# A change to a kernel

A Trainium2 kernel in raw Bass. Each change is traced through the code before it is run; then its result is given, and at the end why.

## The inputs

From the reference program:

~~~python
D_MODEL = 1024
BATCH = 1
SEQ = 256
DEPTH = 2
N_MIXERS = 2
N_CONV_LAYERS = (DEPTH + 1) // 2
N_ATTN_LAYERS = DEPTH // 2
D_FF = 2816
CONV_WIDTH = 31
DIFF_HEAD_DIM = 64
N_DIFF_HEADS = D_MODEL // (2 * DIFF_HEAD_DIM)
Q_BLOCK = 128
EPS = 1e-6
kernel_name = "hybrid_conformer_conv_diff_attn_macaron"
_drawn_inputs = setup_inputs
def setup_inputs(seed: int = 0) -> dict:
    key = jax.random.key(seed)
    ks = jax.random.split(key, 24)
    D, F, W, H, d = D_MODEL, D_FF, CONV_WIDTH, N_DIFF_HEADS, DIFF_HEAD_DIM
    NC, NA = N_CONV_LAYERS, N_ATTN_LAYERS
    nrm = lambda k, shape, s: jax.random.normal(k, shape, jnp.float32) * s
    gain = lambda k, shape: 1.0 + nrm(k, shape, 0.02)
    return {
        "x": nrm(ks[0], (BATCH, SEQ, D), 1.0),
        "ffn_norm": gain(ks[1], (DEPTH, 2, D)),
        "ffn_w_in": nrm(ks[2], (DEPTH, 2, D, 2 * F), D ** -0.5),
        "ffn_w_out": nrm(ks[3], (DEPTH, 2, F, D), F ** -0.5),
        "mix_norm": gain(ks[4], (DEPTH, D)),
        "conv_w_in": nrm(ks[5], (NC, D, 2 * D), D ** -0.5),
        "conv_b_in": nrm(ks[6], (NC, 2 * D), 0.02),
        "conv_dw": nrm(ks[7], (NC, W, D), W ** -0.5),
        "conv_dw_b": nrm(ks[8], (NC, D), 0.02),
        "conv_ln_g": gain(ks[9], (NC, D)),
        "conv_ln_b": nrm(ks[10], (NC, D), 0.02),
        "conv_w_out": nrm(ks[11], (NC, D, D), D ** -0.5),
        "conv_b_out": nrm(ks[12], (NC, D), 0.02),
        "attn_w_qkv": nrm(ks[13], (NA, D, 3 * D), D ** -0.5),
        "attn_q_norm": gain(ks[14], (NA, d)),
        "attn_k_norm": gain(ks[15], (NA, d)),
        "attn_lq1": nrm(ks[16], (NA, d), 0.1),
        "attn_lk1": nrm(ks[17], (NA, d), 0.1),
        "attn_lq2": nrm(ks[18], (NA, d), 0.1),
        "attn_lk2": nrm(ks[19], (NA, d), 0.1),
        "attn_subln_g": gain(ks[20], (NA, 2 * d)),
        "attn_w_out": nrm(ks[21], (NA, D, D), D ** -0.5),
    }
def setup_inputs(seed=0):
    import zlib
    import numpy as np
    out = dict(_drawn_inputs(seed))
    spreads = {}
    factors = {'ffn_norm': 3.373,
     'mix_norm': 2.917,
     'conv_b_in': 3.73,
     'conv_ln_g': 3.484,
     'conv_ln_b': 3.742,
     'attn_q_norm': 7.459,
     'attn_k_norm': 7.827,
     'attn_subln_g': 6.488}
    for name, (base, spread) in spreads.items():
        noise = np.random.default_rng([zlib.crc32(name.encode()), seed]).standard_normal(out[name].shape)
        drawn = base * np.exp(spread * noise) if base else spread * noise
        out[name] = __import__('jax').numpy.asarray(drawn.astype(out[name].dtype))
    for name, factor in factors.items():
        out[name] = (out[name] * factor).astype(out[name].dtype)
    return out
~~~

## The kernel

This version passes the check below. Parts that the changes do not touch are left out, as marked.

~~~python
import math
from contextlib import ExitStack
import numpy as np
import concourse.bass as bass
from concourse import mybir
ALU = mybir.AluOpType
ACT = mybir.ActivationFunctionType
F32 = mybir.dt.float32
F32R = mybir.dt.float32r
AX_X = mybir.AxisListType.X
P = 128
D = 1024
T = 256
TT = T // P
KT = D // P
F = 2816
W = 31
PAD = W - 1
H = 8
DH = 64
EPS = 1e-6
DEPTH = 2
LAMBDA_INIT = 0.8 - 0.6 * math.exp(-0.3 * 1)
HUGE = 3e38
FAR = 1e36
CH = 256
FCH = F // CH
BANK = 512
UNIT = 2048
HALF = UNIT // 2
RAW = 3
RING = 6
AHEAD = 4
MIX = 7552
VK = 3
ROWS = W + 3
PC = 64
GROUPS = (D - VK * P) // PC
SHIFTS = 16
LAG = SHIFTS - 1
HALVES = 2 * GROUPS
HALF_COLS = SHIFTS * PC
DIAG_RING = 4
STAGES = [("ffn", 0, 0, FCH), ("conv", 0, 0, 2 * D // BANK), ("ffn", 0, 1, FCH),
          ("ffn", 1, 0, FCH), ("attn", 1, 0, 3 * D // BANK), ("ffn", 1, 1, FCH)]
SECOND = {"ffn": FCH, "conv": KT // 2, "attn": KT // 2}
UNIT0, CHUNK0, OUT0, FFN0 = [], [], [], []
_u = _c = _o = _f = 0
for _kind, _, _, _chunks in STAGES:
# ... lines 50 to 57 left out
UNITS = _u
CONV, ATTN = 1, 4
POWERS = [("turn", 0, 0), ("turn", 1, 0), ("ln", 0, 0), ("turn", 2, 0), ("turn", 3, 0), ("turn", 4, 0)] \
    + [("qk", m, t) for m in range(4) for t in range(TT)] \
    + [("out", g, t) for g in range(2) for t in range(TT)] + [("turn", 5, 0)]
POWER_AT = {key: n for n, key in enumerate(POWERS)}
GROUP = 4
QKV_CHUNKS = [0, 2, 4, 1, 3, 5]
Q_OR_K = [0, 1, 3, 4]
STEPS = H * TT
EARLY = 4
TAPS_DONE = [VK * W - EARLY - 2, VK * W - EARLY - 1, VK * W]
def trunk(nc, x, ffn_norm, mix_norm, conv_b_in, conv_b_out,
          attn_q_norm, attn_k_norm, attn_lq1, attn_lk1, attn_lq2, attn_lk2, attn_subln_g,
          shape_consts, conv_table, conv_diags, units, out):
    with ExitStack() as ctx:
        def sb(name, shape, dt=F32):
            return ctx.enter_context(nc.sbuf_tensor(name, shape, dt))
        def sem(name):
            return ctx.enter_context(nc.semaphore(name))
        raw = [sb(f"raw{i}", [P, UNIT]) for i in range(RAW)]
        w_hi = [sb(f"w_hi{i}", [P, UNIT], F32R) for i in range(RING)]
        w_lo = [sb(f"w_lo{i}", [P, UNIT], F32R) for i in range(RING)]
        xs = sb("xs", [P, TT, D])
        xg = sb("xg", [P, TT, D])
        gain = sb("gain", [P, 2, D])
        a_hi = sb("a_hi", [P, KT, T], F32R)
        a_lo = sb("a_lo", [P, KT, T], F32R)
        h_hi = sb("h_hi", [P, 2, 2, T], F32R)
        h_lo = sb("h_lo", [P, 2, 2, T], F32R)
        hs = sb("hs", [P, 2, TT, CH])
        hid, sil = hs[:, 0, :, :], hs[:, 1, :, :]
        consts = sb("consts", [P, P + 2 * P])
        ident = consts[:, 0:P]
        dist = consts[:, P:3 * P]
        ss = sb("ss", [P, 6, TT, 2])
        rstd = sb("rstd", [P, 6, TT])
        msq = sb("msq", [P, 6, TT])
# ... lines 96 to 99 left out
        acc = ctx.enter_context(nc.psum_tensor("acc", [P, 4, BANK], F32))
        pg = ctx.enter_context(nc.psum_tensor("pg", [P, 2, BANK], F32))
        pt = ctx.enter_context(nc.psum_tensor("pt", [P, 2, BANK], F32))
# ... lines 103 to 110 left out
        cv = mix[:, at:at + KT * T].rearrange("p (k n) -> p k n", k=KT)
# ... lines 112 to 127 left out
        at += 1
        assert at <= MIX
        b_in = xg
        at = 0
        qT = mix[:, at:at + H * T].rearrange("p (h n) -> p h n", h=H)
        at += H * T
        kT = mix[:, at:at + H * T].rearrange("p (h n) -> p h n", h=H)
# ... lines 135 to 159 left out
        raw_ready = [sem(f"raw_ready{i}") for i in range(RAW)]
        hi_done = sem("hi_done")
        lo_done = sem("lo_done")
        unit_begun = sem("unit_begun")
        x_loaded = [sem(f"x_loaded{t}") for t in range(TT)]
        consts_loaded = sem("consts_loaded")
        gain0_loaded = sem("gain0_loaded")
        gain_loaded = [sem("gain_loaded0"), sem("gain_loaded1")]
        x_ready = sem("x_ready")
        xg_ready = sem("xg_ready")
        turned = sem("turned")
        a_hi_done = sem("a_hi_done")
        a_lo_done = sem("a_lo_done")
# ... lines 173 to 178 left out
        chunk_out = sem("chunk_out")
        hid_turned = sem("hid_turned")
        h_hi_done = sem("h_hi_done")
# ... lines 182 to 225 left out
        block = ctx.enter_context(nc.Block())
        def sums(g):
            return acc[:, 2 + g % 2, 0:P]
        def by_parity(j):
            return (pg, pt)[j // 2][:, j % 2, :].rearrange("p (i n) -> p i n", i=2)
        @block.sync
        def _(sp):
            def load(n):
                if n >= RAW:
                    sp.wait_ge(lo_done, 2 * (n - RAW + 1))
                sp.dma_start(raw[n % RAW][:, :], units[n]).then_inc(raw_ready[n % RAW], 16)
            for t in range(TT):
                sp.dma_start(xs[:, t, :], x[0, t * P:(t + 1) * P, :]).then_inc(x_loaded[t], 16)
            for n in range(UNITS):
                load(n)
            for half in range(2):
                for t in range(TT):
                    sp.wait_ge(x_ready, 4 * 5 + 2 * half + t + 1)
                    sp.dma_start(out[0, t * P:(t + 1) * P, half * BANK:(half + 1) * BANK],
                                 xs[:, t, half * BANK:(half + 1) * BANK]).then_inc(out_stored, 16)
            sp.wait_ge(out_stored, 16 * 4)
        @block.gpsimd
        def _(pool):
            gains = [ffn_norm[0, 0], mix_norm[0], ffn_norm[0, 1], ffn_norm[1, 0], mix_norm[1], ffn_norm[1, 1]]
            def load_gain(n):
                pool.dma_start(gain[:, n % 2, :], gains[n].partition_broadcast(P)).then_inc(gain_loaded[n % 2], 16)
# ... lines 252 to 259 left out
            for n, (kind, a, t) in enumerate(POWERS):
# ... lines 261 to 268 left out
                pool.wait_ge(mean_done, n + 1)
                nc.gpsimd.tensor_tensor(dst, src, exponent[:, 0:src.shape[-1]], ALU.pow).then_inc(power_done, 1)
                if kind == "turn" and a == 0:
                    pool.wait_ge(hi_done, 2 * 8)
                    load_gain(1)
                    pool.dma_start(table, conv_table).then_inc(table_loaded, 16)
                    pool.dma_start(b_out, conv_b_out[0].partition_broadcast(P)).then_inc(b_out_loaded, 16)
                if kind == "turn" and a < 4:
                    pool.wait_ge(xg_ready, 4 * (a + 1))
                    load_gain(a + 2)
                if kind == "turn" and a == 0:
                    for h in range(DIAG_RING):
# ... lines 281 to 295 left out
        def _(pe):
            def unit_ready(n, i=0):
                pe.wait_ge(lo_done, 2 * (n + 1) + i * 2 * RING)
# ... lines 299 to 307 left out
                    if ends is not None:
                        mm.then_inc(ends, 1)
            def first_unit(n, part, banks, hooks={}, i=0, norm=None):
                if n:
                    unit_ready(n, i)
                else:
                    pe.wait_ge(lo_done, 1)
                hi, lo = w_hi[n % RING], w_lo[n % RING]
                pieces = [(k, t) for k in range(4) for t in range(TT)]
                if norm is not None:
                    pieces.sort(key=lambda piece: piece[1])
                for j, (k, t) in enumerate(pieces):
                    if j in hooks:
                        hooks[j]()
                    if norm is not None and k == 0:
                        pe.wait_ge(a_lo_done, 4 * norm + 2 * part + t + 1)
                    if n == 0 and j == 2:
                        unit_ready(n)
                    kt = 4 * part + k
                    cols = slice(k * BANK, (k + 1) * BANK)
                    tok = slice(t * P, (t + 1) * P)
                    end = kt == KT - 1
                    products([banks[t]], a_hi[:, kt, tok], a_lo[:, kt, tok], [(hi[:, cols], lo[:, cols])],
                             kt == 0, end, j == 0, chunk_done if end else None)
            def second_unit(s, n, left, first, last, hooks={}, i=0, by_tile=False):
                unit_ready(n, i)
                hi, lo = w_hi[n % RING], w_lo[n % RING]
                def part(k, t, halves, end, begins):
                    s_hi, s_lo = left(k)
                    tok = slice(t * P, (t + 1) * P)
                    moves = [(hi[:, k * D + h * BANK:k * D + (h + 1) * BANK],
                              lo[:, k * D + h * BANK:k * D + (h + 1) * BANK]) for h in halves]
                    products([acc[:, 2 * t + h, :] for h in halves], s_hi[:, tok], s_lo[:, tok], moves,
                             first and k == 0, end, begins, acc_done if end else None)
                if last:
                    for h in range(2):
                        for t in range(TT):
                            if h == t == 1 and s + 1 < len(STAGES):
                                turn(s + 1, 0, 0)
                            for k in range(2):
                                part(k, t, (h,), k == 1, h == t == k == 0)
                else:
                    pieces = [(k, t) for k in range(2) for t in range(TT)]
                    if by_tile:
                        pieces.sort(key=lambda piece: piece[1])
                    for j, (k, t) in enumerate(pieces):
                        if j in hooks:
                            hooks[j]()
                        part(k, t, (0, 1), False, j == 0)
            def turn(r, half, t):
                pe.wait_ge(xg_ready, 4 * r + 2 * half + t + 1)
                if half:
                    pe.wait_ge(a_lo_done, 4 * r + t + 1)
                for k in range(4):
                    mm = pe.transpose(pt[:, t, k * P:(k + 1) * P],
                                      xg[:, t, half * BANK + k * P:half * BANK + (k + 1) * P], ident)
                mm.then_inc(turned, 1)
            def enter(s, banks):
                turn(s, 0, 1)
                first_unit(UNIT0[s], 0, banks, {5: lambda: turn(s, 1, 0), 6: lambda: turn(s, 1, 1)}, norm=s)
                first_unit(UNIT0[s] + 1, 1, banks, norm=s)
            def ffn(s):
                f, u, o0 = FFN0[s], UNIT0[s], OUT0[s]
                banks = [pg[:, t, :] for t in range(TT)]
                banks0 = [acc[:, 2 * t, :] for t in range(TT)]
                def turn_hidden(c, i=0):
                    pe.wait_ge(chunk_out, 2 * (o0 + c + 1) + i * 4)
                    for k in range(2):
                        for t in range(TT):
                            mm = pe.transpose(pt[:, 0, (2 * k + t) * P:(2 * k + t + 1) * P],
                                              hid[:, t, k * P:(k + 1) * P], ident)
                    mm.then_inc(hid_turned, 1)
                def hidden_ready(c, i=0):
                    pe.wait_ge(h_lo_done, FCH * f + c + 1 + i * 2)
                def left(slot):
                    return lambda k: (h_hi[:, slot, k, :], h_lo[:, slot, k, :])
                enter(s, banks0)
                def chunk(c, b, i, first):
                    if c > 1:
                        pe.wait_ge(chunk_out, 2 * (o0 + c) + i * 4)
                    n = u + 2 + 3 * (c - 1)
                    first_unit(n, 0, banks, {4: lambda: turn_hidden(c - 1, 0)} if first else {}, i)
                    first_unit(n + 1, 1, banks, {}, i)
                    hidden_ready(c - 1, i)
                    second_unit(s, n + 2, left((c - 1) % 2), first, False, {2: lambda: turn_hidden(c, i)}, i)
                chunk(1, 1, 0, True)
                chunk(2, 0, 0, False)
                with pe.Fori(0, (FCH - 3) // 2) as i:
                    chunk(3, 1, i, False)
                    chunk(4, 0, i, False)
                hidden_ready(FCH - 1)
                second_unit(s, u + 32, left((FCH - 1) % 2), False, True)
            def a_left(w):
                return lambda k: (a_hi[:, 2 * w + k, :], a_lo[:, 2 * w + k, :])
# ... lines 402 to 478 left out
            def attn(s):
# ... lines 480 to 580 left out
                second_unit(s, u + 14, a_left(2), False, False,
                            {1: lambda: turn_o(1, 1), 2: lambda: pe.wait_ge(o_lo_done, 4)}, by_tile=True)
                second_unit(s, u + 15, a_left(3), False, True)
            pe.wait_ge(consts_loaded, 16)
            turn(0, 0, 0)
            for s, (kind, _, _, _) in enumerate(STAGES):
                {"ffn": ffn, "conv": conv, "attn": attn}[kind](s)
        @block.scalar
        def _(act):
            def round_half(n, half, i=0):
                if half == 0:
                    act.wait_ge(raw_ready[n % RAW], 16 * (n // RAW + 1) + i * (16 * RING // RAW))
                    if n >= RING:
                        act.wait_ge(unit_begun, n - RING + 2 + i * RING)
                cols = slice(half * HALF, (half + 1) * HALF)
                nc.scalar.copy(w_hi[n % RING][:, cols], raw[n % RAW][:, cols]).then_inc(hi_done, 1)
            def tick(n, i=0, mid=None):
                if n + AHEAD < UNITS:
                    round_half(n + AHEAD, 0, i)
                if mid is not None:
                    mid()
                if n + AHEAD < UNITS:
                    round_half(n + AHEAD, 1, i)
            def turn(r, half, t):
                act.wait_ge(turned, 4 * r + 2 * half + t + 1)
                nc.scalar.copy(a_hi[:, 4 * half:4 * half + 4, t * P:(t + 1) * P],
                               pt[:, t, :].rearrange("p (k n) -> p k n", k=4)).then_inc(a_hi_done, 1)
            def square(r, half, t):
                if r == 0:
                    act.wait_ge(x_loaded[t], 16)
                else:
                    act.wait_ge(x_ready, 4 * (r - 1) + 2 * half + t + 1)
                if 4 * r + 2 * half + t >= 2:
                    act.wait_ge(ss_done, 4 * r + 2 * half + t - 1)
                nc.scalar.activation(junk[:, t, :], xs[:, t, half * BANK:(half + 1) * BANK], ACT.Square,
                                     accum_out=ss[:, r, t, half:half + 1]).then_inc(ss_done, 1)
            def enter(s):
                n = UNIT0[s] + AHEAD
                for half in range(2):
                    for t in range(TT):
                        turn(s, half, t)
                    for t in range(TT):
                        square(s, half, t)
                    round_half(n, half)
            def ffn(s):
                f, u, c0 = FFN0[s], UNIT0[s], CHUNK0[s]
                def gate(c, i=0):
                    for t in range(TT):
                        act.wait_ge(chunk_done, 2 * (c0 + c) + t + 1 + i * 4)
                        src = pg[:, t, 0:CH] if c else acc[:, 2 * t, 0:CH]
                        nc.scalar.activation(sil[:, t, :], src, ACT.Silu,
                                             scale=rstd[:, s, t:t + 1]).then_inc(silu_done, 1)
                def hidden(c, i=0):
                    act.wait_ge(hid_turned, FCH * f + c + 1 + i * 2)
                    nc.scalar.copy(h_hi[:, c % 2, :, :].rearrange("p k n -> p (k n)"), pt[:, 0, :]).then_inc(h_hi_done, 1)
                if s == 0:
                    for half in range(2):
                        for t in range(TT):
                            square(s, half, t)
                    for t in range(TT):
                        turn(s, 0, t)
                    for n in range(3):
                        round_half(n, 0)
                        round_half(n, 1)
                    for t in range(TT):
                        turn(s, 1, t)
                    round_half(3, 0)
                    round_half(3, 1)
                    tick(u)
                else:
                    enter(s)
                if s:
                    tick(u + 1)
                act.wait_ge(power_done, POWER_AT["turn", s, 0] + 1)
                gate(0)
                if s == 0:
                    tick(u + 1)
                tick(u + 2, 0, lambda: hidden(0))
                def chunk(c, i, skip_first):
                    n = u + 2 + 3 * (c - 1)
                    if not skip_first:
                        tick(n, i)
                    tick(n + 1, i)
                    gate(c, i)
                    tick(n + 2, i, lambda: hidden(c, i))
                chunk(1, 0, True)
                chunk(2, 0, False)
                peel = s == len(STAGES) - 1
                with act.Fori(0, (FCH - 3) // 2 - peel) as i:
                    chunk(3, i, False)
                    chunk(4, i, False)
                if peel:
                    chunk(FCH - 2, 0, False)
                    chunk(FCH - 1, 0, False)
                tick(u + 32)
            def conv(s):
                u, c0 = UNIT0[s], CHUNK0[s]
# ... lines 678 to 731 left out
            def attn(s):
# ... lines 733 to 757 left out
                def set_bias(h):
                    if h >= 2:
                        act.wait_ge(mx_done, 2 * h - 2)
                    nc.scalar.activation(bias[:, h % 2, :], dist, ACT.Copy, scale=-2.0 ** (-8.0 * (h + 1) / H)).then_inc(bias_set, 1)
# ... lines 762 to 797 left out
                tick(u + 1)
                act.wait_ge(lam_sum, 1)
                nc.scalar.activation(lsum, lsum, ACT.Exp).then_inc(lam_exp, 1)
                set_bias(0)
                set_bias(1)
                tick(u + 2)
                act.wait_ge(power_done, POWER_AT["turn", s, 0] + 1)
                take(0)
                tick(u + 3)
# ... lines 807 to 861 left out
                round_o(1, 1)
                tick(u + 14)
                tick(u + 15)
            act.dma_start(gain[:, 0, :], ffn_norm[0, 0].partition_broadcast(P)).then_inc(gain0_loaded, 16)
            act.dma_start(consts[:, :], shape_consts).then_inc(consts_loaded, 16)
            for s, (kind, _, _, _) in enumerate(STAGES):
                {"ffn": ffn, "conv": conv, "attn": attn}[kind](s)
        @block.vector
        def _(dve):
# ... lines 871 to 875 left out
            def power_ready(*key):
                dve.wait_ge(power_done, POWER_AT[key] + 1)
            def rest_half(n, half, i=0):
                dve.wait_ge(hi_done, 2 * n + half + 1 + i * 2 * RING)
                cols = slice(half * HALF, (half + 1) * HALF)
                nc.vector.tensor_tensor(w_lo[n % RING][:, cols], raw[n % RAW][:, cols],
                                        w_hi[n % RING][:, cols].bitcast(F32), ALU.subtract).then_inc(lo_done, 1)
            def tick(n, i=0, mid=None):
                if n + AHEAD < UNITS:
                    rest_half(n + AHEAD, 0, i)
                if mid is not None:
                    mid()
                if n + AHEAD < UNITS:
                    rest_half(n + AHEAD, 1, i)
            def update(r, half, t, scale):
                cols = slice(half * BANK, (half + 1) * BANK)
                dve.wait_ge(acc_done, 4 * (r - 1) + 2 * half + t + 1)
                nc.vector.scalar_tensor_tensor(out=xs[:, t, cols], in0=acc[:, 2 * t + half, :], scalar=scale,
                                               in1=xs[:, t, cols], op0=ALU.mult, op1=ALU.add).then_inc(x_ready, 1)
            def times_gain(r, half, t):
                cols = slice(half * BANK, (half + 1) * BANK)
                if r:
                    dve.wait_ge(x_ready, 4 * (r - 1) + 2 * half + t + 1)
                    dve.wait_ge(gain_loaded[r % 2], 16 * ((r + 1) // 2))
                else:
                    dve.wait_ge(x_loaded[t], 16)
                    dve.wait_ge(gain0_loaded, 16)
                nc.vector.tensor_tensor(xg[:, t, cols], xs[:, t, cols], gain[:, r % 2, cols], ALU.mult).then_inc(xg_ready, 1)
            def turn_rest(r, half, t):
                dve.wait_ge(a_hi_done, 4 * r + 2 * half + t + 1)
                dst = (slice(None), slice(4 * half, 4 * half + 4), slice(t * P, (t + 1) * P))
                nc.vector.tensor_tensor(a_lo[dst], pt[:, t, :].rearrange("p (k n) -> p k n", k=4),
                                        a_hi[dst].bitcast(F32), ALU.subtract).then_inc(a_lo_done, 1)
            def token_factors(r):
                dve.wait_ge(ss_done, 4 * (r + 1))
                link(nc.vector.tensor_tensor(msq[:, r, :], ss[:, r, :, 0], ss[:, r, :, 1], ALU.add))
                nc.vector.tensor_scalar(msq[:, r, :], msq[:, r, :], 1.0 / D, EPS, ALU.mult, ALU.add).then_inc(mean_done, 1)
            def enter(s, scale):
                if s == 0:
                    for half in range(2):
                        for t in range(TT):
                            times_gain(s, half, t)
                    for t in range(TT):
                        turn_rest(s, 0, t)
                    for n in range(3):
                        rest_half(n, 0)
                        rest_half(n, 1)
                    for t in range(TT):
                        turn_rest(s, 1, t)
                    token_factors(s)
                    rest_half(3, 0)
                    rest_half(3, 1)
# ... lines 928 to 940 left out
                token_factors(s)
                rest_half(n, 1)
            def ffn(s):
                f, u, c0 = FFN0[s], UNIT0[s], CHUNK0[s]
                def gated(c, i=0):
                    for t in range(TT):
                        dve.wait_ge(silu_done, 2 * (FCH * f + c) + t + 1 + i * 4)
                        src = pg[:, t, CH:2 * CH] if c else acc[:, 2 * t, CH:2 * CH]
                        nc.vector.scalar_tensor_tensor(out=hid[:, t, :], in0=src,
                                                       scalar=rstd[:, s, t:t + 1], in1=sil[:, t, :],
                                                       op0=ALU.mult, op1=ALU.mult).then_inc(chunk_out, 1)
                def hidden(c, i=0):
                    dve.wait_ge(h_hi_done, FCH * f + c + 1 + i * 2)
                    nc.vector.tensor_tensor(h_lo[:, c % 2, :, :].rearrange("p k n -> p (k n)"), pt[:, 0, :],
                                            h_hi[:, c % 2, :, :].rearrange("p k n -> p (k n)").bitcast(F32),
                                            ALU.subtract).then_inc(h_lo_done, 1)
                if s:
                    tick(u + 1)
                power_ready("turn", s, 0)
                gated(0)
                if s == 0:
                    tick(u + 1)
                tick(u + 2, 0, lambda: hidden(0))
                def chunk(c, i, skip_first):
                    n = u + 2 + 3 * (c - 1)
                    if not skip_first:
                        tick(n, i)
                    tick(n + 1, i)
                    gated(c, i)
                    tick(n + 2, i, lambda: hidden(c, i))
                chunk(1, 0, True)
                chunk(2, 0, False)
                peel = s == len(STAGES) - 1
                with dve.Fori(0, (FCH - 3) // 2 - peel) as i:
                    chunk(3, i, False)
                    chunk(4, i, False)
                if peel:
                    chunk(FCH - 2, 0, False)
                    chunk(FCH - 1, 0, False)
                tick(u + 32)
            def conv(s):
                u, c0 = UNIT0[s], CHUNK0[s]
# ... lines 983 to 1185 left out
NAMES = ["x", "ffn_norm", "mix_norm", "conv_b_in", "conv_b_out", "attn_q_norm", "attn_k_norm", "attn_lq1",
# ... lines 1187 to 1195 left out
    for s, (kind, layer, which, chunks) in enumerate(STAGES):
# ... lines 1197 to 1220 left out
def kernel(**inputs):
# ... lines 1222 to 1224 left out
    arrays, args = {}, []
    for name in NAMES:
        a = np.ascontiguousarray(inputs[name])
        arrays[f"in_{name}"] = a
        args.append(nc.dram_tensor(f"in_{name}", a.shape, mybir.dt.from_np(a.dtype), kind="ExternalInput").ap())
    away = np.arange(P)[:, None] + P - np.arange(2 * P)[None, :]
    consts = np.concatenate([np.eye(P), np.where(away < 0, FAR, away)], axis=1).astype(np.float32)
    arrays["in_consts"] = consts
    args.append(nc.dram_tensor("in_consts", consts.shape, F32, kind="ExternalInput").ap())
    table, spread = conv_layouts(*(np.asarray(inputs[n])[0] for n in ("conv_dw", "conv_dw_b", "conv_ln_g", "conv_ln_b")))
    for name, a in (("in_conv_table", table), ("in_conv_diags", spread)):
        arrays[name] = a
        args.append(nc.dram_tensor(name, a.shape, mybir.dt.from_np(a.dtype), kind="ExternalInput").ap())
# ... lines 1238 to 1240 left out
    args.append(nc.dram_tensor("in_units", a.shape, F32, kind="ExternalInput").ap())
    y = nc.dram_tensor("out_y", (1, T, D), F32, kind="ExternalOutput").ap()
# ... lines 1243 to 1245 left out
~~~

## The check

Each version is built for the chip and then run in the instruction-level simulator with its race detector on. The run must end, and the outputs must be finite and agree with the reference within bounds. A version can fail by a data race, a semaphore race, a deadlock, NaN or inf, wrong values, a read of memory that it has not written, or a refusal by the build. The simulator fills memory that was never written with NaN and refuses most reads of bytes that still belong to an earlier tile.

## Change 1, to the kernel above

~~~diff
--- before.py
+++ after.py
@@ -31,6 +31,8 @@
 RAW = 3
 RING = 6
 AHEAD = 4
+PIECED = 2
+WARM = (7, 4)
 MIX = 7552
 VK = 3
 ROWS = W + 3
@@ -69,7 +71,7 @@
 TAPS_DONE = [VK * W - EARLY - 2, VK * W - EARLY - 1, VK * W]
 def trunk(nc, x, ffn_norm, mix_norm, conv_b_in, conv_b_out,
           attn_q_norm, attn_k_norm, attn_lq1, attn_lk1, attn_lq2, attn_lk2, attn_subln_g,
-          shape_consts, conv_table, conv_diags, units, out):
+          shape_first, shape_dist, conv_table, conv_diags, units, out):
     with ExitStack() as ctx:
         def sb(name, shape, dt=F32):
             return ctx.enter_context(nc.sbuf_tensor(name, shape, dt))
@@ -87,9 +89,10 @@
         h_lo = sb("h_lo", [P, 2, 2, T], F32R)
         hs = sb("hs", [P, 2, TT, CH])
         hid, sil = hs[:, 0, :, :], hs[:, 1, :, :]
-        consts = sb("consts", [P, P + 2 * P])
-        ident = consts[:, 0:P]
-        dist = consts[:, P:3 * P]
+        first = sb("first", [P, P + KT])
+        ident = first[:, 0:P]
+        gain0 = first[:, P:P + KT]
+        dist = sb("dist", [P, 2 * P])[:, :]
         ss = sb("ss", [P, 6, TT, 2])
         rstd = sb("rstd", [P, 6, TT])
         msq = sb("msq", [P, 6, TT])
@@ -128,6 +131,7 @@
         at += 1
         assert at <= MIX
         b_in = xg
+        hT = cv[:, 0:2, :]
         at = 0
         qT = mix[:, at:at + H * T].rearrange("p (h n) -> p h n", h=H)
         at += H * T
@@ -161,9 +165,15 @@
         hi_done = sem("hi_done")
         lo_done = sem("lo_done")
         unit_begun = sem("unit_begun")
-        x_loaded = [sem(f"x_loaded{t}") for t in range(TT)]
-        consts_loaded = sem("consts_loaded")
-        gain0_loaded = sem("gain0_loaded")
+        x_loaded = [[sem(f"x_loaded{half}{t}") for t in range(TT)] for half in range(2)]
+        first_loaded = sem("first_loaded")
+        dist_loaded = sem("dist_loaded")
+        warm_set = sem("warm_set")
+        quarter_ready = [[sem(f"quarter_ready{n}{k}") for k in range(4)] for n in range(PIECED)]
+        even_hi_done = sem("even_hi_done")
+        even_lo_done = sem("even_lo_done")
+        tile_hi_done = sem("tile_hi_done")
+        tile_lo_done = sem("tile_lo_done")
         gain_loaded = [sem("gain_loaded0"), sem("gain_loaded1")]
         x_ready = sem("x_ready")
         xg_ready = sem("xg_ready")
@@ -226,6 +236,11 @@
         block = ctx.enter_context(nc.Block())
         def sums(g):
             return acc[:, 2 + g % 2, 0:P]
+        def first_turn(block, k):
+            if block == 0:
+                return (pt[:, 0, 0:P], pt[:, 1, 0:P], acc[:, 1, 0:P], acc[:, 3, 0:P])[k]
+            cols = slice(k % 2 * P, (k % 2 + 1) * P)
+            return (pg[:, k // 2, cols], pt[:, k // 2, cols], acc[:, 1 + k // 2 * 2, cols])[block - 1]
         def by_parity(j):
             return (pg, pt)[j // 2][:, j % 2, :].rearrange("p (i n) -> p i n", i=2)
         @block.sync
@@ -234,9 +249,23 @@
                 if n >= RAW:
                     sp.wait_ge(lo_done, 2 * (n - RAW + 1))
                 sp.dma_start(raw[n % RAW][:, :], units[n]).then_inc(raw_ready[n % RAW], 16)
-            for t in range(TT):
-                sp.dma_start(xs[:, t, :], x[0, t * P:(t + 1) * P, :]).then_inc(x_loaded[t], 16)
-            for n in range(UNITS):
+            def load_quarter(n, k):
+                cols = slice(k * BANK, (k + 1) * BANK)
+                sp.dma_start(raw[n][:, cols], units[n][:, cols]).then_inc(quarter_ready[n][k], 16)
+            def load_x(half, t):
+                cols = slice(half * BANK, (half + 1) * BANK)
+                sp.dma_start(xs[:, t, cols], x[0, t * P:(t + 1) * P, cols]).then_inc(x_loaded[half][t], 16)
+            load_x(0, 0)
+            load_quarter(0, 0)
+            load_quarter(0, 1)
+            load_x(0, 1)
+            load_quarter(0, 2)
+            load_quarter(0, 3)
+            load_x(1, 0)
+            load_x(1, 1)
+            for k in range(4):
+                load_quarter(1, k)
+            for n in range(PIECED, UNITS):
                 load(n)
             for half in range(2):
                 for t in range(TT):
@@ -271,10 +300,12 @@
                 if kind == "turn" and a == 0:
                     pool.wait_ge(hi_done, 2 * 8)
                     load_gain(1)
+                    pool.dma_start(dist[:, :], shape_dist).then_inc(dist_loaded, 16)
                     pool.dma_start(table, conv_table).then_inc(table_loaded, 16)
                     pool.dma_start(b_out, conv_b_out[0].partition_broadcast(P)).then_inc(b_out_loaded, 16)
                 if kind == "turn" and a < 4:
-                    pool.wait_ge(xg_ready, 4 * (a + 1))
+                    if a:
+                        pool.wait_ge(xg_ready, 4 * a)
                     load_gain(a + 2)
                 if kind == "turn" and a == 0:
                     for h in range(DIAG_RING):
@@ -308,21 +339,30 @@
                     if ends is not None:
                         mm.then_inc(ends, 1)
             def first_unit(n, part, banks, hooks={}, i=0, norm=None):
-                if n:
+                early = norm == 0
+                if n >= 4:
                     unit_ready(n, i)
-                else:
-                    pe.wait_ge(lo_done, 1)
                 hi, lo = w_hi[n % RING], w_lo[n % RING]
                 pieces = [(k, t) for k in range(4) for t in range(TT)]
-                if norm is not None:
+                if early:
+                    pieces.sort(key=lambda piece: (piece[0] // 2, piece[1]))
+                elif norm is not None:
                     pieces.sort(key=lambda piece: piece[1])
                 for j, (k, t) in enumerate(pieces):
                     if j in hooks:
                         hooks[j]()
-                    if norm is not None and k == 0:
+                    if early:
+                        block = 2 * part + t
+                        if k == 3:
+                            pe.wait_ge(a_lo_done, block + 1)
+                        else:
+                            pe.wait_ge(tile_lo_done, 3 * block + k + 1)
+                    elif norm is not None and k == 0:
                         pe.wait_ge(a_lo_done, 4 * norm + 2 * part + t + 1)
-                    if n == 0 and j == 2:
-                        unit_ready(n)
+                    if early and k % 2 == 0:
+                        pe.wait_ge(even_lo_done, 2 * n + k // 2 + 1)
+                    elif n < 4:
+                        pe.wait_ge(lo_done, 2 * n + k // 2 + 1)
                     kt = 4 * part + k
                     cols = slice(k * BANK, (k + 1) * BANK)
                     tok = slice(t * P, (t + 1) * P)
@@ -355,14 +395,26 @@
                             hooks[j]()
                         part(k, t, (0, 1), False, j == 0)
             def turn(r, half, t):
-                pe.wait_ge(xg_ready, 4 * r + 2 * half + t + 1)
+                if r:
+                    pe.wait_ge(xg_ready, 4 * (r - 1) + 2 * half + t + 1)
+                else:
+                    pe.wait_ge(x_loaded[half][t], 16)
                 if half:
                     pe.wait_ge(a_lo_done, 4 * r + t + 1)
                 for k in range(4):
-                    mm = pe.transpose(pt[:, t, k * P:(k + 1) * P],
-                                      xg[:, t, half * BANK + k * P:half * BANK + (k + 1) * P], ident)
+                    mm = pe.transpose(pt[:, t, k * P:(k + 1) * P] if r else first_turn(2 * half + t, k),
+                                      (xg if r else xs)[:, t, half * BANK + k * P:half * BANK + (k + 1) * P], ident)
                 mm.then_inc(turned, 1)
+            def warm_up(count):
+                for _ in range(count):
+                    pe.matmul(pg[:, 0, :], h_hi[:, 0, 0, 0:P], h_hi[:, 0, :, :].rearrange("p k n -> p (k n)"),
+                              start=True, stop=True)
             def enter(s, banks):
+                if s == 0:
+                    first_unit(0, 0, banks, {2: lambda: turn(0, 0, 1), 4: lambda: turn(0, 1, 0)}, norm=0)
+                    turn(0, 1, 1)
+                    first_unit(1, 1, banks, norm=0)
+                    return
                 turn(s, 0, 1)
                 first_unit(UNIT0[s], 0, banks, {5: lambda: turn(s, 1, 0), 6: lambda: turn(s, 1, 1)}, norm=s)
                 first_unit(UNIT0[s] + 1, 1, banks, norm=s)
@@ -370,8 +422,9 @@
                 f, u, o0 = FFN0[s], UNIT0[s], OUT0[s]
                 banks = [pg[:, t, :] for t in range(TT)]
                 banks0 = [acc[:, 2 * t, :] for t in range(TT)]
-                def turn_hidden(c, i=0):
-                    pe.wait_ge(chunk_out, 2 * (o0 + c + 1) + i * 4)
+                def turn_last():
+                    c = FCH - 1
+                    pe.wait_ge(chunk_out, 2 * (o0 + c + 1))
                     for k in range(2):
                         for t in range(TT):
                             mm = pe.transpose(pt[:, 0, (2 * k + t) * P:(2 * k + t + 1) * P],
@@ -382,19 +435,21 @@
                 def left(slot):
                     return lambda k: (h_hi[:, slot, k, :], h_lo[:, slot, k, :])
                 enter(s, banks0)
-                def chunk(c, b, i, first):
+                def chunk(c, i, first, last=False):
                     if c > 1:
                         pe.wait_ge(chunk_out, 2 * (o0 + c) + i * 4)
                     n = u + 2 + 3 * (c - 1)
-                    first_unit(n, 0, banks, {4: lambda: turn_hidden(c - 1, 0)} if first else {}, i)
+                    first_unit(n, 0, banks, {}, i)
                     first_unit(n + 1, 1, banks, {}, i)
                     hidden_ready(c - 1, i)
-                    second_unit(s, n + 2, left((c - 1) % 2), first, False, {2: lambda: turn_hidden(c, i)}, i)
-                chunk(1, 1, 0, True)
-                chunk(2, 0, 0, False)
-                with pe.Fori(0, (FCH - 3) // 2) as i:
-                    chunk(3, 1, i, False)
-                    chunk(4, 0, i, False)
+                    second_unit(s, n + 2, left((c - 1) % 2), first, False, {2: turn_last} if last else {}, i)
+                chunk(1, 0, True)
+                chunk(2, 0, False)
+                with pe.Fori(0, (FCH - 3) // 2 - 1) as i:
+                    chunk(3, i, False)
+                    chunk(4, i, False)
+                chunk(FCH - 2, 0, False)
+                chunk(FCH - 1, 0, False, True)
                 hidden_ready(FCH - 1)
                 second_unit(s, u + 32, left((FCH - 1) % 2), False, True)
             def a_left(w):
@@ -581,15 +636,18 @@
                 second_unit(s, u + 14, a_left(2), False, False,
                             {1: lambda: turn_o(1, 1), 2: lambda: pe.wait_ge(o_lo_done, 4)}, by_tile=True)
                 second_unit(s, u + 15, a_left(3), False, True)
-            pe.wait_ge(consts_loaded, 16)
+            pe.wait_ge(warm_set, 1)
+            warm_up(WARM[0])
+            pe.wait_ge(first_loaded, 16)
             turn(0, 0, 0)
+            warm_up(WARM[1])
             for s, (kind, _, _, _) in enumerate(STAGES):
                 {"ffn": ffn, "conv": conv, "attn": attn}[kind](s)
         @block.scalar
         def _(act):
             def round_half(n, half, i=0):
                 if half == 0:
-                    act.wait_ge(raw_ready[n % RAW], 16 * (n // RAW + 1) + i * (16 * RING // RAW))
+                    act.wait_ge(raw_ready[n % RAW], 16 * (n // RAW + (n % RAW >= PIECED)) + i * (16 * RING // RAW))
                     if n >= RING:
                         act.wait_ge(unit_begun, n - RING + 2 + i * RING)
                 cols = slice(half * HALF, (half + 1) * HALF)
@@ -607,7 +665,7 @@
                                pt[:, t, :].rearrange("p (k n) -> p k n", k=4)).then_inc(a_hi_done, 1)
             def square(r, half, t):
                 if r == 0:
-                    act.wait_ge(x_loaded[t], 16)
+                    act.wait_ge(x_loaded[half][t], 16)
                 else:
                     act.wait_ge(x_ready, 4 * (r - 1) + 2 * half + t + 1)
                 if 4 * r + 2 * half + t >= 2:
@@ -630,20 +688,41 @@
                         src = pg[:, t, 0:CH] if c else acc[:, 2 * t, 0:CH]
                         nc.scalar.activation(sil[:, t, :], src, ACT.Silu,
                                              scale=rstd[:, s, t:t + 1]).then_inc(silu_done, 1)
-                def hidden(c, i=0):
+                def hidden(c, i=0, last=False):
                     act.wait_ge(hid_turned, FCH * f + c + 1 + i * 2)
-                    nc.scalar.copy(h_hi[:, c % 2, :, :].rearrange("p k n -> p (k n)"), pt[:, 0, :]).then_inc(h_hi_done, 1)
+                    nc.scalar.copy(h_hi[:, c % 2, :, :].rearrange("p k n -> p (k n)"),
+                                   pt[:, 0, :] if last else hT.rearrange("p k n -> p (k n)")).then_inc(h_hi_done, 1)
                 if s == 0:
+                    def tile(half, t, k):
+                        act.wait_ge(turned, 2 * half + t + 1)
+                        kt = 4 * half + k
+                        nc.scalar.activation(a_hi[:, kt, t * P:(t + 1) * P], first_turn(2 * half + t, k), ACT.Copy,
+                                             scale=gain0[:, kt:kt + 1]).then_inc(a_hi_done if k == 3 else tile_hi_done, 1)
+                    def quarter(n, k):
+                        act.wait_ge(quarter_ready[n][k], 16)
+                        cols = slice(k * BANK, (k + 1) * BANK)
+                        nc.scalar.copy(w_hi[n][:, cols], raw[n][:, cols]).then_inc(hi_done if k % 2 else even_hi_done, 1)
+                    act.wait_ge(first_loaded, 16)
+                    tile(0, 0, 0)
+                    quarter(0, 0)
+                    tile(0, 0, 1)
+                    quarter(0, 1)
+                    tile(0, 0, 2)
+                    tile(0, 0, 3)
+                    for k in range(4):
+                        tile(0, 1, k)
+                    quarter(0, 2)
+                    quarter(0, 3)
+                    for t in range(TT):
+                        for k in range(4):
+                            tile(1, t, k)
+                    for k in range(4):
+                        quarter(1, k)
+                    round_half(2, 0)
+                    round_half(2, 1)
                     for half in range(2):
                         for t in range(TT):
                             square(s, half, t)
-                    for t in range(TT):
-                        turn(s, 0, t)
-                    for n in range(3):
-                        round_half(n, 0)
-                        round_half(n, 1)
-                    for t in range(TT):
-                        turn(s, 1, t)
                     round_half(3, 0)
                     round_half(3, 1)
                     tick(u)
@@ -656,22 +735,20 @@
                 if s == 0:
                     tick(u + 1)
                 tick(u + 2, 0, lambda: hidden(0))
-                def chunk(c, i, skip_first):
+                def chunk(c, i, skip_first, last=False):
                     n = u + 2 + 3 * (c - 1)
                     if not skip_first:
                         tick(n, i)
                     tick(n + 1, i)
                     gate(c, i)
-                    tick(n + 2, i, lambda: hidden(c, i))
+                    tick(n + 2, i, lambda: hidden(c, i, last))
                 chunk(1, 0, True)
                 chunk(2, 0, False)
-                peel = s == len(STAGES) - 1
-                with act.Fori(0, (FCH - 3) // 2 - peel) as i:
+                with act.Fori(0, (FCH - 3) // 2 - 1) as i:
                     chunk(3, i, False)
                     chunk(4, i, False)
-                if peel:
-                    chunk(FCH - 2, 0, False)
-                    chunk(FCH - 1, 0, False)
+                chunk(FCH - 2, 0, False)
+                chunk(FCH - 1, 0, False, True)
                 tick(u + 32)
             def conv(s):
                 u, c0 = UNIT0[s], CHUNK0[s]
@@ -798,6 +875,7 @@
                 tick(u + 1)
                 act.wait_ge(lam_sum, 1)
                 nc.scalar.activation(lsum, lsum, ACT.Exp).then_inc(lam_exp, 1)
+                act.wait_ge(dist_loaded, 16)
                 set_bias(0)
                 set_bias(1)
                 tick(u + 2)
@@ -862,8 +940,7 @@
                 round_o(1, 1)
                 tick(u + 14)
                 tick(u + 15)
-            act.dma_start(gain[:, 0, :], ffn_norm[0, 0].partition_broadcast(P)).then_inc(gain0_loaded, 16)
-            act.dma_start(consts[:, :], shape_consts).then_inc(consts_loaded, 16)
+            act.dma_start(first[:, :], shape_first).then_inc(first_loaded, 16)
             for s, (kind, _, _, _) in enumerate(STAGES):
                 {"ffn": ffn, "conv": conv, "attn": attn}[kind](s)
         @block.vector
@@ -894,12 +971,8 @@
                                                in1=xs[:, t, cols], op0=ALU.mult, op1=ALU.add).then_inc(x_ready, 1)
             def times_gain(r, half, t):
                 cols = slice(half * BANK, (half + 1) * BANK)
-                if r:
-                    dve.wait_ge(x_ready, 4 * (r - 1) + 2 * half + t + 1)
-                    dve.wait_ge(gain_loaded[r % 2], 16 * ((r + 1) // 2))
-                else:
-                    dve.wait_ge(x_loaded[t], 16)
-                    dve.wait_ge(gain0_loaded, 16)
+                dve.wait_ge(x_ready, 4 * (r - 1) + 2 * half + t + 1)
+                dve.wait_ge(gain_loaded[r % 2], 16 * ((r + 1) // 2))
                 nc.vector.tensor_tensor(xg[:, t, cols], xs[:, t, cols], gain[:, r % 2, cols], ALU.mult).then_inc(xg_ready, 1)
             def turn_rest(r, half, t):
                 dve.wait_ge(a_hi_done, 4 * r + 2 * half + t + 1)
@@ -912,16 +985,45 @@
                 nc.vector.tensor_scalar(msq[:, r, :], msq[:, r, :], 1.0 / D, EPS, ALU.mult, ALU.add).then_inc(mean_done, 1)
             def enter(s, scale):
                 if s == 0:
-                    for half in range(2):
-                        for t in range(TT):
-                            times_gain(s, half, t)
+                    def tile(half, t, k):
+                        block, kt = 2 * half + t, 4 * half + k
+                        behind = k if block == 0 else k | 1
+                        if behind == 3:
+                            dve.wait_ge(a_hi_done, block + 1)
+                        else:
+                            dve.wait_ge(tile_hi_done, 3 * block + behind + 1)
+                        tok = slice(t * P, (t + 1) * P)
+                        nc.vector.scalar_tensor_tensor(out=a_lo[:, kt, tok], in0=first_turn(block, k),
+                                                       scalar=gain0[:, kt:kt + 1], in1=a_hi[:, kt, tok].bitcast(F32),
+                                                       op0=ALU.mult, op1=ALU.subtract) \
+                            .then_inc(a_lo_done if k == 3 else tile_lo_done, 1)
+                    def quarter(n, k):
+                        if k % 2:
+                            dve.wait_ge(hi_done, 2 * n + k // 2 + 1)
+                        else:
+                            dve.wait_ge(even_hi_done, 2 * n + k // 2 + 1)
+                        cols = slice(k * BANK, (k + 1) * BANK)
+                        nc.vector.tensor_tensor(w_lo[n][:, cols], raw[n][:, cols], w_hi[n][:, cols].bitcast(F32),
+                                                ALU.subtract).then_inc(lo_done if k % 2 else even_lo_done, 1)
+                    nc.vector.memset(h_hi[:, 0, :, :].bitcast(F32), 1.0).then_inc(warm_set, 1)
+                    dve.wait_ge(first_loaded, 16)
+                    tile(0, 0, 0)
+                    quarter(0, 0)
+                    tile(0, 0, 1)
+                    quarter(0, 1)
+                    tile(0, 0, 2)
+                    tile(0, 0, 3)
+                    for k in range(4):
+                        tile(0, 1, k)
+                    quarter(0, 2)
+                    quarter(0, 3)
                     for t in range(TT):
-                        turn_rest(s, 0, t)
-                    for n in range(3):
-                        rest_half(n, 0)
-                        rest_half(n, 1)
-                    for t in range(TT):
-                        turn_rest(s, 1, t)
+                        for k in range(4):
+                            tile(1, t, k)
+                    for k in range(4):
+                        quarter(1, k)
+                    rest_half(2, 0)
+                    rest_half(2, 1)
                     token_factors(s)
                     rest_half(3, 0)
                     rest_half(3, 1)
@@ -941,7 +1043,7 @@
                 token_factors(s)
                 rest_half(n, 1)
             def ffn(s):
-                f, u, c0 = FFN0[s], UNIT0[s], CHUNK0[s]
+                f, u, c0, o0 = FFN0[s], UNIT0[s], CHUNK0[s], OUT0[s]
                 def gated(c, i=0):
                     for t in range(TT):
                         dve.wait_ge(silu_done, 2 * (FCH * f + c) + t + 1 + i * 4)
@@ -949,34 +1051,44 @@
                         nc.vector.scalar_tensor_tensor(out=hid[:, t, :], in0=src,
                                                        scalar=rstd[:, s, t:t + 1], in1=sil[:, t, :],
                                                        op0=ALU.mult, op1=ALU.mult).then_inc(chunk_out, 1)
-                def hidden(c, i=0):
+                def turn_hidden(c, i=0):
+                    dve.wait_ge(chunk_out, 2 * (o0 + c + 1) + i * 4)
+                    for a in range(4):
+                        for b in range(4):
+                            mm = nc.vector.transpose(
+                                hT[b * 32:(b + 1) * 32, :, :].rearrange("p k (t n) -> p k t n", t=TT)[:, :, :, a * 32:(a + 1) * 32],
+                                hid[a * 32:(a + 1) * 32, :, :].rearrange("p t (k n) -> p k t n", k=2)[:, :, :, b * 32:(b + 1) * 32])
+                    mm.then_inc(hid_turned, 1)
+                def hidden(c, i=0, last=False):
                     dve.wait_ge(h_hi_done, FCH * f + c + 1 + i * 2)
-                    nc.vector.tensor_tensor(h_lo[:, c % 2, :, :].rearrange("p k n -> p (k n)"), pt[:, 0, :],
+                    nc.vector.tensor_tensor(h_lo[:, c % 2, :, :].rearrange("p k n -> p (k n)"),
+                                            pt[:, 0, :] if last else hT.rearrange("p k n -> p (k n)"),
                                             h_hi[:, c % 2, :, :].rearrange("p k n -> p (k n)").bitcast(F32),
                                             ALU.subtract).then_inc(h_lo_done, 1)
                 if s:
                     tick(u + 1)
                 power_ready("turn", s, 0)
                 gated(0)
+                turn_hidden(0)
                 if s == 0:
                     tick(u + 1)
                 tick(u + 2, 0, lambda: hidden(0))
-                def chunk(c, i, skip_first):
+                def chunk(c, i, skip_first, last=False):
                     n = u + 2 + 3 * (c - 1)
                     if not skip_first:
                         tick(n, i)
                     tick(n + 1, i)
                     gated(c, i)
-                    tick(n + 2, i, lambda: hidden(c, i))
+                    if not last:
+                        turn_hidden(c, i)
+                    tick(n + 2, i, lambda: hidden(c, i, last))
                 chunk(1, 0, True)
                 chunk(2, 0, False)
-                peel = s == len(STAGES) - 1
-                with dve.Fori(0, (FCH - 3) // 2 - peel) as i:
+                with dve.Fori(0, (FCH - 3) // 2 - 1) as i:
                     chunk(3, i, False)
                     chunk(4, i, False)
-                if peel:
-                    chunk(FCH - 2, 0, False)
-                    chunk(FCH - 1, 0, False)
+                chunk(FCH - 2, 0, False)
+                chunk(FCH - 1, 0, False, True)
                 tick(u + 32)
             def conv(s):
                 u, c0 = UNIT0[s], CHUNK0[s]
@@ -1228,9 +1340,11 @@
         arrays[f"in_{name}"] = a
         args.append(nc.dram_tensor(f"in_{name}", a.shape, mybir.dt.from_np(a.dtype), kind="ExternalInput").ap())
     away = np.arange(P)[:, None] + P - np.arange(2 * P)[None, :]
-    consts = np.concatenate([np.eye(P), np.where(away < 0, FAR, away)], axis=1).astype(np.float32)
-    arrays["in_consts"] = consts
-    args.append(nc.dram_tensor("in_consts", consts.shape, F32, kind="ExternalInput").ap())
+    gain0 = np.asarray(inputs["ffn_norm"])[0, 0].reshape(KT, P).T
+    first = np.ascontiguousarray(np.concatenate([np.eye(P, dtype=np.float32), gain0], axis=1))
+    for name, a in (("in_first", first), ("in_dist", np.where(away < 0, FAR, away).astype(np.float32))):
+        arrays[name] = a
+        args.append(nc.dram_tensor(name, a.shape, F32, kind="ExternalInput").ap())
     table, spread = conv_layouts(*(np.asarray(inputs[n])[0] for n in ("conv_dw", "conv_dw_b", "conv_ln_g", "conv_ln_b")))
     for name, a in (("in_conv_table", table), ("in_conv_diags", spread)):
         arrays[name] = a
~~~

### Trace

1. Hunks in order.
- Constants `PIECED = 2`, `WARM = (7, 4)`; two new arguments.
- `consts` splits into `first` (`ident`, `gain0`) and `dist`; `hT = cv[:, 0:2, :]` aliases `mix`.
- New semaphores: `x_loaded[half][t]`, `quarter_ready`, `even_*`, `tile_*`, `warm_set`, `first_loaded`, `dist_loaded`.
- `first_turn`: PSUM places in `pt`, `pg`, `acc` 1 and 3 for stage 0.
- SP: `x` in halves, units 0 and 1 in quarters.
- Pool: loads `dist`; the `xg_ready` wait becomes `4 * a`.
- PE: waits in `first_unit`; `turn` reads `xs` for r = 0; `warm_up` into `pg` bank 0; `turn_hidden` leaves except `turn_last`; loop of 3 trips plus chunks 9, 10.
- ACT: `raw_ready` value; `tile`, `quarter`; `hidden` reads `hT`; `dist_loaded` wait.
- DVE: memset of `h_hi` slot 0, `tile`, `quarter`, 16 transposes `hid` to `hT`.
- Host: `in_first`, `in_dist`.

2. Counts. `raw_ready` now counts only n ≥ 2. Formula `16 * (n // 3 + (n % 3 >= 2))`: n = 2 gives 16, n = 3 gives 16 (first counted load of slot 0), n = 5 gives 32, n = 6 gives 32. `hi_done` and `lo_done` rise on odd quarters, so 2 per unit as before. An even quarter precedes its odd one on the same engine, and its own wait covers its data. `a_hi_done` and `a_lo_done` rise once per block (k = 3), reaching 4 after stage 0. `xg_ready` loses 4, and both printed waits are lowered by 4. `load_gain(2)` loses its wait; `gain[:, 0]` has no earlier user now, and `gain_loaded[0]` reaches 16 for r = 2 as `16 * ((r + 1) // 2)` asks. The counts agree.

3. Does `warm_up(WARM[1])` collide with block 1 in `pg`? Both are PE writes. The Trainium skill, PSUM — Partial Sum Buffer, states that matmuls start and complete in program order, so `turn(0, 0, 1)` overwrites the warm-up. ACT reads `pg` only after `turned >= 2`. The first warm-up follows `warm_set`. ACT's `hidden(0)` rewrites `h_hi` slot 0 only after `hid_turned`, which descends from `chunk_done`, later PE work. The memset writes a float32r tensor through `.bitcast(F32)` and a float32r matmul reads it; whether the build objects, the Trainium skill does not say.

4. Stage 0 banks.
- Block 0: pt0, pt1, acc1, acc3, one tile each.
- Block 1: pg0 (k = 0, 1), pg1 (k = 2, 3).
- Block 2: pt0, pt1. Block 3: acc1, acc3.
- Products write acc0, acc2.

Can ACT and DVE read one bank together? For blocks 1 to 3 `behind = k | 1`: DVE k = 0, 1 waits `tile_hi_done >= 3 * block + 2`, which is ACT's k = 1; k = 2, 3 wait `a_hi_done >= block + 1`. ACT has left that bank by then. Block 2 overwrites pt after `a_lo_done >= 1`, DVE's tile (0, 0, 3), which waited `a_hi_done >= 1`. Block 3 follows `a_lo_done >= 2`. Every reuse has its wait.

5. Deadlock in unit 0? Piece order is (0,0), (1,0), (0,1), (1,1), (2,0), (3,0), (2,1), (3,1). Hook 2 runs `turn(0, 0, 1)` just before piece (0,1), which waits `tile_lo_done >= 4`; ACT's block 1 needs only `turned >= 2`. Hook 4 needs `a_lo_done >= 1`, already reachable. Piece (2,0) waits `even_lo_done >= 2`, quarter (0,2), which follows block 1 tiles on ACT and DVE. Unit 1 waits `even_lo_done` 3, 4 and `lo_done` 3, 4, after blocks 2, 3 have turned. Units 2, 3 wait `lo_done` 5 to 8. No cycle appears. Chunk 1 writes `pg` after piece (3,1) waited `a_lo_done >= 2`, the last reader of block 1. The gain: partition p of tile kt is feature kt·128 + p, and `gain0[p, kt]` from `reshape(KT, P).T` is the same feature.

6. Removed waits. PE `turn_hidden(c)` waited `chunk_out >= 2 * (o0 + c + 1)`. `pg` reuse: chunk c > 1 still waits `2 * (o0 + c)`, gated(c−1). For `acc`: chunk 0 accumulates in acc0 and acc2, read by `gate(0)` and `gated(0)`. `second_unit` of chunk 1 overwrites them after `hidden_ready(0)`, `h_lo_done >= FCH * f + 1`. That is DVE's `hidden(0)`, which follows `turn_hidden(0)` and its wait on `chunk_out`. The order survives.

7. `hT` ring of one buffer. Chunk c: DVE transposes write `hT`, `hid_turned` rises; ACT `hidden(c)` reads it; DVE `hidden(c)` waits `h_hi_done >= 11f + c + 1` and reads it; `turn_hidden(c+1)` comes later on DVE, behind that wait, so ACT's read is complete. Only the 16th transpose increments; DVE's queue is strict FIFO and the blocks are disjoint. `hid` is rewritten by `gated(c+1)` after the transposes, a write after a read on one engine; by then DVE `hidden(c)` has waited `h_hi_done`, which ACT raises behind its wait on `hid_turned`, so the transposes are complete. Values: c = 0 waits `chunk_out` 2(o0+1); c = 3, i = 2 (chunk 7) waits 2(o0+4)+8 = 2(o0+8); chunk 9 waits 2(o0+10); chunk 10 uses `turn_last`. `hid_turned` totals 10 + 1 = 11 = FCH, and PE's increment follows gated(10), after the ten from DVE.

8. Transpose geometry. Source: partitions a·32.., free [k, t, 32] at hidden column k·128 + b·32. Destination: partitions b·32.., [k, t, 32] at token t·128 + a·32. So `hT[b·32+j, k, t·128+a·32+i] = hid[a·32+i, t, k·128+b·32+j]`, the layout (2k+t)·128 that `pt` had. Each instruction is four 32×32 blocks on 32 partitions, with one SBUF input and a start at a quadrant boundary; the Trainium skill, VectorE: DVE Perf Modes, gives the DVE transpose as 32×32 blocks into SBUF. Whether a 4-D pattern with different start quadrants is accepted, it does not say.

9. `h_hi` slot reuse. ACT `hidden(c)` overwrites slot c % 2, read by PE in `second_unit` of chunk c−1. `hid_turned` for c follows gated(c), silu, and `chunk_done` of chunk c, later matmuls in program order. `turn_last` writes pt0 long after `a_lo_done` reached 4s + 4.

10. Loop peel. Loop bodies are chunks 3, 4 with i = 0..2; units n ≥ u + 8, so `n >= 4` holds, and `n + AHEAD < UNITS` holds through chunk 8. Peeled chunks 9, 10 use absolute values.

11. Aliases. `hT` lies in `mix`, shared with conv and attention data. At stage 2 and 5 its first write follows `chunk_done` of chunk 0, after the mixer's last `second_unit`. Pool loads `table` and others into buffers during stage 0; their placement relative to `cv`, the rest of DVE `enter`, `conv`, `attn` and `products` are left out. `dist` is read in `set_bias` after `dist_loaded`. SBUF grows by 32 bytes per partition; semaphores by about 15.

12. Weighing. No printed line shows a certain fault. The riskiest new accesses are the two-engine reads of shared PSUM banks in stage 0, closed by `behind = k if block == 0 else k | 1`, and the DVE writes of `hT`, closed by `dve.wait_ge(h_hi_done, ...)` in `hidden`. The open risks rank as a build refusal of the DVE transpose or of the bitcast memset feeding a float32r matmul, then a race flagged on `hT` or `hid`. The version is expected to pass.

Verdict before the run: it passes the check (chance of passing: 62 in 100).

### Result

The version passed the check. It also gave the right result on a Trainium2 chip.

## Why change 1 passed

A near version failed with a data race:

~~~text
PsumBankConflict: PSUM bank conflict (core 0): DVE READ(pt) and the earlier Activation READ(pt) both use PSUM bank 6, partitions 0-31, and nothing orders them: the earlier instruction is Activation instruction #7 and engine DVE is only synchronized with Activation instructions through #2.
Prior Instruction I-4308 : ACT Activation wait:S[turned]>=1 out=[dt.float32r@a_hi_set+768:[[2048, 128], [1, 128]]] in=[dt.float32@pt_set+384:[[1024, 128], [1, 128]], 0, dt.float32@first_set+131:[[136, 128], [1, 1]], 0] func=ActivationFunctionType.Copy  update:S[a_hi_done]++1
[cut]
~~~

From that version to this one:

~~~diff
--- before.py
+++ after.py
@@ -237,4 +237,9 @@
         def sums(g):
             return acc[:, 2 + g % 2, 0:P]
+        def first_turn(block, k):
+            if block == 0:
+                return (pt[:, 0, 0:P], pt[:, 1, 0:P], acc[:, 1, 0:P], acc[:, 3, 0:P])[k]
+            cols = slice(k % 2 * P, (k % 2 + 1) * P)
+            return (pg[:, k // 2, cols], pt[:, k // 2, cols], acc[:, 1 + k // 2 * 2, cols])[block - 1]
         def by_parity(j):
             return (pg, pt)[j // 2][:, j % 2, :].rearrange("p (i n) -> p i n", i=2)
@@ -398,5 +403,5 @@
                     pe.wait_ge(a_lo_done, 4 * r + t + 1)
                 for k in range(4):
-                    mm = pe.transpose(pt[:, t, k * P:(k + 1) * P],
+                    mm = pe.transpose(pt[:, t, k * P:(k + 1) * P] if r else first_turn(2 * half + t, k),
                                       (xg if r else xs)[:, t, half * BANK + k * P:half * BANK + (k + 1) * P], ident)
                 mm.then_inc(turned, 1)
@@ -692,5 +697,5 @@
                         act.wait_ge(turned, 2 * half + t + 1)
                         kt = 4 * half + k
-                        nc.scalar.activation(a_hi[:, kt, t * P:(t + 1) * P], pt[:, t, k * P:(k + 1) * P], ACT.Copy,
+                        nc.scalar.activation(a_hi[:, kt, t * P:(t + 1) * P], first_turn(2 * half + t, k), ACT.Copy,
                                              scale=gain0[:, kt:kt + 1]).then_inc(a_hi_done if k == 3 else tile_hi_done, 1)
                     def quarter(n, k):
@@ -983,10 +988,11 @@
                     def tile(half, t, k):
                         block, kt = 2 * half + t, 4 * half + k
-                        if k == 3:
+                        behind = k if block == 0 else k | 1
+                        if behind == 3:
                             dve.wait_ge(a_hi_done, block + 1)
                         else:
-                            dve.wait_ge(tile_hi_done, 3 * block + k + 1)
+                            dve.wait_ge(tile_hi_done, 3 * block + behind + 1)
                         tok = slice(t * P, (t + 1) * P)
-                        nc.vector.scalar_tensor_tensor(out=a_lo[:, kt, tok], in0=pt[:, t, k * P:(k + 1) * P],
+                        nc.vector.scalar_tensor_tensor(out=a_lo[:, kt, tok], in0=first_turn(block, k),
                                                        scalar=gain0[:, kt:kt + 1], in1=a_hi[:, kt, tok].bitcast(F32),
                                                        op0=ALU.mult, op1=ALU.subtract) \
~~~

The weak place is stage 0, where ACT's `tile` and DVE's `tile` both read each transposed tile from PSUM, with DVE one step behind. The deciding rule is in the Trainium skill, PSUM — Partial Sum Buffer: two engines on one bank × quadrant collide, even read against read and at disjoint columns. The message agrees.

The near version put all four tiles of a block in `pt[:, t, k * P:(k + 1) * P]`, one bank. I-4308 is ACT's tile k = 3 of block 0: `pt_set+384` is 3·128, `first_set+131` is `gain0` column 3, and it raises `a_hi_done`. The DVE read is not printed, but the message has DVE synchronized with ACT only through #2. Counting ACT's DMA as #1, #2 is its tile k = 0 and #7 its tile k = 3. So the DVE read is tile k = 0, whose only wait on ACT was `tile_hi_done >= 1`, so nothing ordered it against ACT's later reads of bank 6.

In the passing version, `first_turn` gives block 0 four banks (`pt` 0 and 1, `acc` 1 and 3), so DVE waits only for its own tile. Blocks 1 to 3 hold two tiles per bank, and `behind = k if block == 0 else k | 1` holds DVE until ACT has read both. No run of either half alone is shown.

Later stages still read a whole `pt` bank from both engines. There ACT copies it in one instruction, and `turn_rest` waits on `a_hi_done`.

The trace in hindsight. Step 4 decided it: it listed the banks of each block, with one tile to a bank in block 0, where the near version's message reports its conflict, and showed that in blocks 1 to 3 `k | 1` keeps DVE off a bank until ACT has left it.

Step 11 rested on left-out lines for where `cv` lies against the other data in `mix`. Steps 3, 9 and 11 relied on the partly printed `products` for `chunk_done`.

The result settles the doubts of steps 3 and 8: the build accepted the bitcast memset into `h_hi` and the 4-D `nc.vector.transpose`, and the chip run gave the right result. The race detector flagged nothing on `hT` or `hid`.

To carry over. When one whole-bank PSUM read is split into per-tile reads that ACT and DVE both make, map each tile to its bank. Check that the trailing engine waits for the leading engine's last read of that bank, not only for its read of the same tile.
